# A change to a kernel

A Trainium2 kernel in raw Bass. Each change is traced through the code before it is run; then its result is given, and at the end why.

## The inputs

From the reference program:

~~~python
D_MODEL = 1024
BATCH = 1
SEQ = 512
DEPTH = 2
CHUNK = 64
Q_BLOCK = 128
HEAD_DIM = 64
N_HEADS_TOTAL = D_MODEL // HEAD_DIM
N_HEADS_B = N_HEADS_TOTAL // 4
N_HEADS_A = (N_HEADS_TOTAL - N_HEADS_B) // 2
N_HEADS_C = N_HEADS_TOTAL - N_HEADS_A - N_HEADS_B
DIFF_QK_DIM = HEAD_DIM // 2
DIFF_V_DIM = HEAD_DIM
WIDTH_A = N_HEADS_A * HEAD_DIM
WIDTH_B = N_HEADS_B * DIFF_V_DIM
WIDTH_C = N_HEADS_C * HEAD_DIM
B_QK_WIDTH = N_HEADS_B * 2 * DIFF_QK_DIM
D_MIX = WIDTH_A + WIDTH_B + WIDTH_C
IN_COLS = 3 * WIDTH_A + 2 * B_QK_WIDTH + WIDTH_B + 3 * WIDTH_C
LEFT_CHUNKS = 8
BAND = (LEFT_CHUNKS + 1) * CHUNK
REL_CLIP = 128
D_FF = 2816
NORM_EPS = 1e-6
NEG_INF = -1e30
FFN_RESIDUAL_WEIGHT = 0.5
N_META = 16
GROUP_HEAD_DIM = 64
D_MIX_2 = D_MODEL
ATTN_HEADS = 8
ATTN_HEAD_DIM = 64
D_ATTN = ATTN_HEADS * ATTN_HEAD_DIM
D_CONV = D_MIX_2 // 4
D_SC = D_MIX_2 - D_ATTN - D_CONV
CONV_KERNEL = 31
SC_KERNEL = 3
FFN_KERNEL = 3
RMS_EPS = 1e-6
LN_EPS = 1e-5
D_IN = sum(IN_SPLITS)
def setup_inputs(seed=0):
    out = dict(first_inputs(seed))
    for name, value in second_inputs(seed + 1).items():
        if name != "x":
            out[name + "_2"] = value
    return out
def setup_inputs(seed=0):
    import zlib
    import numpy as np
    out = dict(_drawn_inputs(seed))
    spreads = {}
    factors = {'diff_lambda_q1': 2.984,
     'diff_lambda_k1': 7.104,
     'a_dw_b_2': 4.28,
     'a_ln_g_2': 2.871,
     'a_ln_b_2': 8.0}
    for name, (base, spread) in spreads.items():
        noise = np.random.default_rng([zlib.crc32(name.encode()), seed]).standard_normal(out[name].shape)
        drawn = base * np.exp(spread * noise) if base else spread * noise
        out[name] = __import__('jax').numpy.asarray(drawn.astype(out[name].dtype))
    for name, factor in factors.items():
        out[name] = (out[name] * factor).astype(out[name].dtype)
    return out
~~~

## The kernel

This version passes the check below. Parts that the changes do not touch are left out, as marked.

~~~python
import math
from contextlib import ExitStack
import concourse.bass as bass
from concourse import mybir
F32 = mybir.dt.float32
F32R = mybir.dt.float32r
ALU = mybir.AluOpType
ACT = mybir.ActivationFunctionType
AX = mybir.AxisListType
P = 128
D = 1024
KD = D // P
# ... lines 13 to 17 left out
LAYERS = 2
# ... lines 19 to 188 left out
    return sum(k is not None for st in STEPS2[:step] for k in st.sums)
KIND = ["F1", "M1", "F1"] * LAYERS + ["M2", "F2"] * LAYERS
LAYER = [g // 3 for g in range(3 * LAYERS)] + [g // 2 for g in range(2 * LAYERS)]
# ... lines 192 to 211 left out
class Chain:
    def __init__(self, eng, sem):
        self.eng, self.sem = eng, sem
        self.base, self.n = 0, 0
    def __call__(self, ins):
        ins.then_inc(self.sem, 1)
        self.n += 1
        return ins
    def wait(self):
        self.eng.wait_ge(self.sem, self.base + self.n)
def program(nc, I, out):
    with ExitStack() as ctx:
        def sb(name, shape, dt=F32):
            return ctx.enter_context(nc.sbuf_tensor(name, shape, dt))
        def sem(name):
            return ctx.enter_context(nc.semaphore(name))
# ... lines 228 to 234 left out
        SS = sb("S", [P, 6, TM + META])
        S = [SS[:, i, :] for i in range(6)]
# ... lines 237 to 249 left out
        bf = sb("bf", [8, LAYERS])
        lneps = sb("lneps", [P, 1])
        nlam = sb("nlam", [P, LAYERS])
        tbias_dram = nc.dram_tensor("tbias_scratch", (LAYERS * 6, P, SEQ), F32).ap()
        rev_dram = nc.dram_tensor("rev_scratch", (LAYERS * 6, 640), F32).ap()
        ps = ctx.enter_context(nc.psum_tensor("ps", [P, 8, 512], F32))
# ... lines 256 to 337 left out
        lam_in = ab("lam_in", [P, 4, LAYERS, 32])
        lam_pr = ab("lam_pr", [P, 2, LAYERS, 32])
        lam_s = ab("lam_s", [P, 2, LAYERS])
        lam_e = ab("lam_e", [P, 2, LAYERS])
        area.close()
        def semaphores(b):
            s = Record()
            s.weights_landed = [sem(f"{b}_weights_landed{i}") for i in range(2)]
            s.weights_hi = sem(f"{b}_weights_hi")
            s.weights_split = sem(f"{b}_weights_split")
            s.granules_done = sem(f"{b}_granules_done")
            s.hidden_free = sem(f"{b}_hidden_free")
            s.gate_in = sem(f"{b}_gate_in")
            s.silu_done = sem(f"{b}_silu_done")
            s.hidden_done = sem(f"{b}_hidden_done")
            s.hidden_hi = sem(f"{b}_hidden_hi")
            s.hidden_lo = sem(f"{b}_hidden_lo")
            s.columns_out = sem(f"{b}_columns_out")
            s.scores_done = sem(f"{b}_scores_done")
            s.scores_free = sem(f"{b}_scores_free")
            s.max_done = sem(f"{b}_max_done")
            s.exp_done = sem(f"{b}_exp_done")
            s.probs_done = sem(f"{b}_probs_done")
            s.transposed = sem(f"{b}_transposed")
            s.transposed_out = sem(f"{b}_transposed_out")
            s.pv_done = sem(f"{b}_pv_done")
            s.o_hi_out = sem(f"{b}_o_hi_out")
            return s
        def edge_semaphores():
            s = Record()
            s.part_done = sem("part_done")
            s.out_free = sem("out_free")
            s.norm_sums = sem("norm_sums")
            s.norm_log = sem("norm_log")
            s.norm_made = sem("norm_made")
            s.x_new = sem("x_new")
# ... lines 374 to 380 stand in the diff
        def first_semaphores(b, s):
            s.o_lo_out = sem(f"{b}_o_lo_out")
            s.slopes = sem(f"{b}_slopes")
            s.b_act_steps = sem(f"{b}_b_act_steps")
            s.b_scaled = sem(f"{b}_b_scaled")
            s.b_hi = sem(f"{b}_b_hi")
            s.b_lo = sem(f"{b}_b_lo")
            s.dve_steps = sem(f"{b}_dve_steps")
            return s
        def second_semaphores(b, s):
            s.up_in = sem(f"{b}_up_in")
            s.last_tap = sem(f"{b}_last_tap")
            s.forget_in = sem(f"{b}_forget_in")
            s.forget_steps = sem(f"{b}_forget_steps")
            s.forget_sums = sem(f"{b}_forget_sums")
            s.forget_hi = sem(f"{b}_forget_hi")
            s.forget_lo = sem(f"{b}_forget_lo")
            s.half_done = sem(f"{b}_half_done")
            s.half_out = sem(f"{b}_half_out")
            s.sums_done = sem(f"{b}_sums_done")
            s.sums_read = sem(f"{b}_sums_read")
            s.norm_made = sem(f"{b}_norm_made")
            s.pw_done = sem(f"{b}_pw_done")
            s.inv_done = sem(f"{b}_inv_done")
            s.a_gate_in = sem(f"{b}_a_gate_in")
            s.a_gate_done = sem(f"{b}_a_gate_done")
            s.dw_taps = sem(f"{b}_dw_taps")
            s.ln_centered = sem(f"{b}_ln_centered")
            s.ln_squared = sem(f"{b}_ln_squared")
            s.ln_scaled = sem(f"{b}_ln_scaled")
            s.ln_silu = sem(f"{b}_ln_silu")
            s.a_lo = sem(f"{b}_a_lo")
            s.pw_out = sem(f"{b}_pw_out")
            s.short_done = sem(f"{b}_short_done")
            s.head_squared = sem(f"{b}_head_squared")
            s.head_scaled = sem(f"{b}_head_scaled")
            s.head_hi = sem(f"{b}_head_hi")
            s.head_lo = sem(f"{b}_head_lo")
            return s
        e = edge_semaphores()
        s_ld = [sem(f"s_ld{i}") for i in range(7)]
        s_ones = sem("s_ones")
# ... lines 423 to 428 stand in the diff
        s_round = sem("s_round")
        s_set, s_dist = sem("s_set"), sem("s_dist")
        s_ot, s_oh, s_oc, s_out = sem("s_ot"), sem("s_oh"), sem("s_oc"), sem("s_out")
        CR = 2
        b1 = Stack(
            n=1, s=first_semaphores("b1",
                                    semaphores("b1")), T=SEQ, off=META, nh=1, TW=P, NT=4, GL=2 * FFN_GRAN + MIX1_GRAN,
            evf_layer=4 * UP_ITERS, conv=False)
        b2 = Stack(
            n=2, s=second_semaphores("b2", semaphores("b2")), T=TM, off=0, nh=2, TW=88, NT=6, GL=FFN_GRAN + MIX2_GRAN,
            evf_layer=2 * UP_ITERS, conv=True)
        last = Stack(
            n=2, s=b2.s, T=LEAD + SEQ, off=META - LEAD, nh=2, TW=b2.TW, NT=b2.NT, GL=b2.GL, evf_layer=b2.evf_layer,
            conv=True)
        def stack2(l):
            return last if l == LAYERS - 1 else b2
        def halves(b):
            return [(h * b.w, b.w) for h in range(b.nh)]
        def pview(b, bank):
            return ps[:, bank:bank + b.nh, 0:b.w]
        def tview(b, ap):
            return ap.rearrange("p (h w) -> p h w", h=b.nh)
        def gain(col, l, c):
            return par[:, bass.ds(l * KD + (col + c), 1)]
        def load_raw(sp, b, g, slot, src, shape):
            sp.wait_ge(b.s.weights_split, g + 1)
            k, c = shape
            dst = raw[slot][:, 0:k * c].rearrange("p (k c) -> p k c", k=k)
            sp.dma_start(dst, src.rearrange("(k p) c -> p k c", p=P)).then_inc(b.s.weights_landed[slot], 16)
        def split_hi(act, b, g, g2, slot, n=1024, into=None):
            act.wait_ge(b.s.weights_landed[slot], 16 * g2 + 16)
            if into is None:
                act.wait_ge(b.s.granules_done, g + 1)
                into = whi[slot]
            act.activation(into[:, 0:n], raw[slot][:, 0:n], ACT.Copy).then_inc(b.s.weights_hi, 1)
        def split_lo(eng, b, g, slot, n=1024, handover=False, hi=None, lo=None):
            if handover:
                eng.wait_ge(b.s.weights_split, g + CR)
            eng.wait_ge(b.s.weights_hi, g + 1)
            hi, lo = (whi[slot], wlo[slot]) if hi is None else (hi, lo)
            eng.tensor_tensor(lo[:, 0:n], raw[slot][:, 0:n], hi[:, 0:n].bitcast(F32),
# ... lines 470 to 484 left out
            if m not in LATE[g] or (KIND[g][0] == "F" and q < 2):
                return whi[q % 2], wlo[q % 2]
            if KIND[g][0] == "F":
                c = 2 * (q - 2)
                return [t[:, c:c + 2, :].rearrange("p a t -> p (a t)") for t in (hhi, hlo)]
            j = 2 * (m - 2) + q
            t = late1 if KIND[g] == "M1" else late2
            return t[:, 2 * j, :], t[:, 2 * j + 1, :]
        def obank(g, m, o):
            if KIND[g] == "M2":
                return 2 * (m % 2) + 4 * o
            return o if KIND[g] == "M1" and m == 0 else 4 * (m % 2) + 2 * o
        def sum_bank(g, what):
            if what == "post 0":
                return 0
            n = {"post 1": 0, "pre 0": 1, "pre 1": 2}[what]
            return {"F1": (1, 3, 1), "M1": (6, 4, 6), "M2": (6, 6, 7), "F2": (6, 6, 7), None: (4, 4, 4)}[
                KIND[g] if g < NSTAGES else None][n]
        def ycols(g, h):
            t0, w = OUT[g][h]
            return OFF[g] + t0, w
        def xcols(g, h):
            t0, w = IN[g][h]
            return OFF[g] + t0, w
        def part_mm(pe, o, wh, wl, hi, lo, first, last):
            pe.matmul(o, wh, hi, start=first, stop=False)
            pe.matmul(o, wh, lo, start=False, stop=False)
            return pe.matmul(o, wl, hi, start=False, stop=last)
        def pe_post_sum(pe, g, h):
            t0, w = OUT[g][h]
            o = ps[:, sum_bank(g, "post 0") if h == 0 else sum_bank(g + 1, "post 1"), 0:w]
            if h == 0:
                pe.wait_ge(e.out_free, OUTS[g] + 3)
            pe.wait_ge(e.y_summed, ADDS[g + 1] - (2 if h == 0 and KIND[g][0] == "M" else 0))
            pe.matmul(o, ones[:, 0:P], acc[:, t0:t0 + w], start=True, stop=False)
            pe.wait_ge(e.y_squared, 8 * (g + 1) - (1 - h) * len(LATE[g]))
            pe.matmul(o, ones[:, 0:P], sq[0][:, t0:t0 + w], start=False, stop=False)
# ... lines 522 to 528 stand in the diff
                      start=True, stop=True).then_inc(e.norm_sums, 1)
        def pe_first(pe, b, g, gb, tiles, rest=()):
            def view(bank, h, apart=False):
                t0, w = IN[g][h]
                return ps[:, bank, t0:t0 + w] if b.nh == 1 and not apart else ps[:, bank + h, 0:w]
            def tile(h, n, t):
                bank, wcol, c, start, stop = t
                t0, w = IN[g][h]
                ws = slice(wcol, wcol + P)
                return part_mm(pe, view(bank, h, not stop_any), whi[n][:, ws], wlo[n][:, ws], xhi[:, c, t0:t0 + w],
                               xlo[:, c, t0:t0 + w], start, stop)
            stop_any = any(t[4] for t in tiles[2])
            for h, (t0, w) in enumerate(IN[g]):
                pe.wait_ge(e.out_free, max(OUTS[g] - 1 + h, 0))
                for p in range(4):
                    now = [(n, t) for n in range(2) for t in tiles[n] if t[2] // 2 == p]
                    pe.wait_ge(e.x_hi, 8 * g + 4 * h + p + 1)
                    for n in range(2):
                        if h == 0 and any(n == i and t is tiles[n][0] for i, t in now):
                            pe.wait_ge(b.s.weights_split, gb + n + 1 + CR)
                        for _, (bank, wcol, c, start, stop) in [i for i in now if i[0] == n]:
                            for wt in (whi, wlo):
                                pe.matmul(view(bank, h), wt[n][:, wcol:wcol + P], xhi[:, c, t0:t0 + w],
                                          start=(start and wt is whi), stop=False)
                    pe.wait_ge(e.x_lo, 8 * g + 4 * h + p + 1)
                    for n, (bank, wcol, c, start, stop) in now:
                        ins = pe.matmul(view(bank, h), whi[n][:, wcol:wcol + P], xlo[:, c, t0:t0 + w],
                                        start=False, stop=stop)
                        if h == 1 and (bank, wcol, c, start, stop) == tiles[n][-1]:
                            ins.then_inc(b.s.granules_done, 1)
                    if h == 0 and p == 1 and g > 0:
                        pe_post_sum(pe, g - 1, 1)
                if h == 0:
                    pe.wait_ge(b.s.weights_split, gb + 2 + 1 + CR)
                    if g == 0:
                        pe.wait_ge(e.x_new, 7)
                half = len(tiles[2]) // 2
# ... lines 566 to 574 left out
                if rest:
                    pe.wait_ge(e.norm_log, pre(g, h))
                for t in rest:
                    ins = tile(h, 2, t)
            ins.then_inc(b.s.granules_done, 1)
        def act_norm(act, idx, bank, dst):
            w = dst.shape[1]
            act.wait_ge(e.norm_sums, idx)
            act.activation(dst, ps[:, bank, 0:w], ACT.Ln, bias=eps[:, :], scale=1.0 / D).then_inc(e.norm_log, 1)
            act.wait_ge(e.norm_log, idx)
            act.activation(dst, dst, ACT.Exp, scale=-0.5).then_inc(e.norm_made, 1)
        def act_post_norm(act, g, h):
            t0, w = OUT[g][h]
            act_norm(act, post(g, h), sum_bank(g, "post 0") if h == 0 else sum_bank(g + 1, "post 1"),
                     bc[:, t0:t0 + w])
        def act_pre_norm(act, g, h):
            t0, w = IN[g][h]
            act_norm(act, pre(g, h), sum_bank(g, f"pre {h}"), r[:, t0:t0 + w])
        def act_x_hi(act, g, col, h, p):
            t0, w = IN[g][h]
            c0, _ = xcols(g, h)
            act.wait_ge(e.x_new, 8 * g + 4 * h + p + 1)
            for c in (2 * p, 2 * p + 1):
                ins = act.activation(xhi[:, c, t0:t0 + w], x[:, c, c0:c0 + w], ACT.Copy, scale=gain(col, LAYER[g], c))
            ins.then_inc(e.x_hi, 1)
        def act_x_square(act, g, h, p):
            c0, w = xcols(g, h)
            act.activation(y[:, 2 * p:2 * p + 2, c0:c0 + w], x[:, 2 * p:2 * p + 2, c0:c0 + w],
                           ACT.Square).then_inc(e.x_squared, 1)
        def dve_x_lo(dve, g, col, h, p):
            t0, w = IN[g][h]
            c0, _ = xcols(g, h)
            dve.wait_ge(e.x_hi, 8 * g + 4 * h + p + 1)
            for c in (2 * p, 2 * p + 1):
                ins = dve.scalar_tensor_tensor(out=xlo[:, c, t0:t0 + w], in0=x[:, c, c0:c0 + w],
                                               scalar=gain(col, LAYER[g], c),
# ... lines 611 to 625 stand in the diff
            n, done = 1, ADDS[g]
            for m in range(LATE[g][0]):
                for o in range(2):
                    if m + o == 0:
                        continue
                    pool.wait_ge(e.y_squared, 8 * g + 2 * m + o + 1)
                    pool.wait_ge(e.y_summed, done)
                    add(acc[:, 0:b.T], sq[o][:, 0:b.T])
                    done += 1
            if KIND[g][0] == "M":
                for h in range(2):
                    t0, w = OUT[g][h]
                    pool.wait_ge(e.y_squared, 8 * g + 5 + 2 * h)
                    for o in range(2):
                        pool.wait_ge(e.y_summed, done)
                        add(acc[:, t0:t0 + w], sq[o][:, t0:t0 + w])
                        done += 1
        def act_yevac(act, b, g, m, post_col):
            for o in range(2):
                c = 2 * m + o
                if c > 2:
                    act.wait_ge(e.y_summed, ADDS[g] + c - 2)
                dst = acc if c == 0 else sq[c % 2]
                act.activation(tview(b, dst[:, 0:b.T]), pview(b, obank(g, m, o)),
                               ACT.Square).then_inc(e.y_squared, 1)
            for o in range(2):
                c = 2 * m + o
                ins = act.activation(tview(b, y[:, c, OFF[g]:OFF[g] + b.T]), pview(b, obank(g, m, o)), ACT.Copy,
                                     scale=gain(post_col, LAYER[g], c))
            ins.then_inc(e.out_free, 1)
        def act_ypart(act, b, g, gb, nq, m, h, post_col):
            t0, w = OUT[g][h]
            y0, _ = ycols(g, h)
            if h == 0:
                act.wait_ge(e.part_done, PARTS[g] + LATE[g].index(m) + 1)
            else:
                act.wait_ge(b.s.granules_done, gb + nq * (m + 1) + CR)
            if KIND[g][0] == "F":
                act.wait_ge(e.y_summed, ADDS[g] + 5)
            else:
                act.wait_ge(e.y_summed, ADDS[g] + 3 + (2 * h + 2 if m == 3 else 0))
            b0, step = obank(g, m, 0) + h, obank(g, m, 1) - obank(g, m, 0)
            for o in range(2):
                ins = act.activation(sq[o][:, t0:t0 + w], ps[:, b0 + o * step, 0:w], ACT.Square)
            ins.then_inc(e.y_squared, 1)
            for o in range(2):
                c = 2 * m + o
                ins = act.activation(y[:, c, y0:y0 + w], ps[:, b0 + o * step, 0:w], ACT.Copy,
                                     scale=gain(post_col, LAYER[g], c))
            ins.then_inc(e.out_free, 1)
        def dve_edge(dve, g, ch, factor, nxt, third=None):
            for h in range(2):
                t0, w = OUT[g][h]
                c0, _ = ycols(g, h)
                dve.wait_ge(e.norm_made, post(g, h))
                dve.wait_ge(e.out_free, OUTS[g + 1] - (1 - h) * len(LATE[g]))
                def t2(p):
                    return tt[p % 2][:, 0:2 * w].rearrange("p (a t) -> p a t", a=2)
                def scaled(p):
                    ch(dve.scalar_tensor_tensor(out=t2(p), in0=y[:, 2 * p:2 * p + 2, c0:c0 + w], scalar=factor,
                                                in1=bc[:, t0:t0 + w].unsqueeze(1).to_broadcast([P, 2, w]),
                                                op0=ALU.mult, op1=ALU.mult))
                scaled(0)
                for p in range(4):
                    x2 = x[:, 2 * p:2 * p + 2, c0:c0 + w]
                    ch.wait()
                    dve.tensor_tensor(x2, x2, t2(p), ALU.add).then_inc(e.x_new, 1)
                    if p < 3:
                        scaled(p + 1)
                    if h == 0 and p == 1 and third is not None:
                        third()
                    if nxt is not None and p > 0:
                        dve_x_lo(dve, g + 1, nxt, h, p - 1)
# ... lines 699 to 706 stand in the diff
            for i, n_ in enumerate(P1):
                sp.dma_start(prow[0][16 * i:16 * i + 16, :], rows(n_)).then_inc(s_ld[0], 16)
            load_raw(sp, b, f.gb(0) + 1, 1, up_rows(0, 1), (4, PAIR))
            sp.dma_start(raw2[:, :].rearrange("p (k c) -> p k c", k=4),
                         up_rows(0, 2).rearrange("(k p) c -> p k c", p=P)).then_inc(s_raw2, 16)
            sp.dma_start(relin[:, :], I["rel_bias"].rearrange("l h r -> (l h) r")).then_inc(s_ld[3], 16)
            for i, n_ in enumerate(["diff_lambda_q1", "diff_lambda_k1", "diff_lambda_q2", "diff_lambda_k2"]):
                sp.dma_start(lam_in[:, i, :, :].rearrange("p l d -> p (l d)"),
                             I[n_].rearrange("l d -> (l d)").partition_broadcast(P)).then_inc(s_ld[4], 16)
            load_raw(sp, b, f.gb(0) + 3, 1, up_rows(0, 3), (4, PAIR))
            with nc.allow_non_contiguous_dma(reason="sixteen forget biases"):
                sp.dma_start(bf[:, :], I["b_forget_2"].rearrange("l h -> h l")).then_inc(s_ld[5], 16)
            sp.wait_ge(s_rev, 2)
            sp.dma_start(rev_dram, rev[:, :]).then_inc(s_revd, 16)
        def sp_ffn(sp, b, l, f, first=False):
            def up_rows(i, q):
                W = f.gate if q < 2 else f.up
                return W[bass.ds(l * D + (q % 2) * 512, 512), bass.ds(i * PAIR + f.upoff * (q // 2), PAIR)]
            if first:
                sp_first(sp, b, f, up_rows)
            with sp.Fori(1 if first else 0, UP_ITERS) as i:
                for q in range(4):
                    load_raw(sp, b, f.gb(l) + 4 * i + q, q % 2, up_rows(i, q), (4, PAIR))
            if first:
                sp.wait_ge(s_revd, 16)
                b0 = rev_dram[0:1, P - 1:P]
                src = bass.AP(tensor=b0.tensor, offset=b0.offset, ap=[[640, 12], [-1, P], [1, SEQ]])
                sp.dma_start(tbias_dram, src).then_inc(s_tbias, 16)
            for m in range(DOWN_PAIRS):
                for q, k in enumerate(DOWN_Q):
                    src = f.down[bass.ds(l * FF + q * 512, k * P), m * PAIR:(m + 1) * PAIR]
                    load_raw(sp, b, f.gb(l) + UP_GRAN + 6 * m + q, q % 2, src, (k, PAIR))
        def pe_up_granule(pe, b, l, f, i, q):
            g = f.gb(l) + 4 * i + q
            pe.wait_ge(b.s.weights_split, g + 1 + CR)
            first = q % 2 == 0
# ... lines 743 to 954 left out
        def dve_ffn(dve, b, g, f, ch):
# ... lines 956 to 959 left out
            def conv(i, up):
# ... lines 961 to 965 left out
                for k in (1, 0):
                    for o in range(2):
# ... lines 968 to 970 left out
                        ins = dve.scalar_tensor_tensor(out=c_, in0=S[o][:, k:k + b.T],
                                                       scalar=tap(l, k, 2 * i + o, up),
                                                       in1=c_, op0=ALU.mult, op1=ALU.add)
# ... lines 974 to 1038 left out
        def dve_out(dve, b, g, gb, qs, ch, first=2):
# ... lines 1040 to 1043 left out
            if KIND[g][1] == "1" and g + 1 < NSTAGES and KIND[g + 1][1] == "2":
                dve.wait_ge(b1.s.weights_split, LAYERS * b1.GL + CR)
# ... lines 1046 to 1054 left out
        def act_first(act):
            col = PRE[KIND_AT[0]]
            first_hi(act, 0, 0)
            act.wait_ge(s_pc, 1)
# ... lines 1059 to 1327 left out
        def dve_mix1(dve, l, ch):
# ... lines 1329 to 1355 left out
            def probabilities(u):
# ... lines 1357 to 1367 left out
                elif kind == "B":
                    ch.wait()
                    for h in range(2):
                        ins = dve.scalar_tensor_tensor(out=w[:, h, 0:n], in0=w[:, h, 0:n], scalar=inv[:, h:h + 1],
                                                       in1=w[:, 2 + h, 0:n], op0=ALU.mult, op1=ALU.add)
# ... lines 1373 to 1386 left out
            def logits(u):
# ... lines 1388 to 1395 left out
                if kind == "A":
# ... lines 1397 to 1399 left out
                    ch(dve.tensor_tensor(w[:, 0:2, 0:n], ps[:, b0:b0 + 2, 0:n], tb[:, 2 * p:2 * p + 2, SEQ - n:SEQ],
                                         ALU.add))
# ... lines 1402 to 1459 left out
        def sp_mix2(sp, l):
            for g in range(OUT2):
# ... lines 1462 to 1464 left out
                c0 = COLS2[col2(g)]
                row = l * D if c0 else l * KD * P
                load_raw(sp, b2, g2b(l) + g, g % 2, win2[bass.ds(row, D), c0:c0 + P], (8, P))
# ... lines 1468 to 1487 left out
        def pe_mix2(pe, l):
            b, s = b2, b2.s
            sub = 3 * LAYERS + 2 * l
# ... lines 1491 to 1543 left out
            def scores(u):
# ... lines 1545 to 1553 left out
                for c0, c1, x_ in parts:
                    for h in range(2):
                        a = 64 * h
                        pe.matmul(ps[:, sbank2(u, h, x_), 0:c1 - c0], m2.q[p % 2][a:a + 64, t0:t0 + P],
                                  m2.k[p % 2][a:a + 64, c0:c1], start=True, stop=False)
                for c0, c1, x_ in parts:
                    d = max(c0, n - nq)
                    for h in range(2):
                        o = ps[:, sbank2(u, h, x_), 0:c1 - c0]
                        pe.matmul(o, sel[64 * h:64 * h + FROWS, 2 * p + h:2 * p + h + 1].to_broadcast([FROWS, P]),
                                  m2.nfx[64 * h:64 * h + FROWS, c0:c1], start=False, stop=False)
                    for h in range(2):
                        o = ps[:, sbank2(u, h, x_), 0:c1 - c0]
                        ins = pe.matmul(o[:, d - c0:c1 - c0], identr[:, :], negr[:, d - (n - nq):c1 - (n - nq)],
# ... lines 1568 to 1581 left out
            def ptrans(u, h, n_step):
# ... lines 1583 to 1586 left out
                if h == 0:
                    bank, c0 = tail_bank(qb)
                    if bank == 6:
                        pe.wait_ge(s.sums_read, XE + sums_before(n_step) + 1)
                    ins = pe.transpose(ps[0:2 * META, bank, c0:c0 + P], m2.wf[u % 3][:, 0:2 * META], ident[:, :])
# ... lines 1592 to 1595 left out
            def pv(u):
# ... lines 1597 to 1602 left out
                c0 = P * max(qb - 1, 0)
                ins = pe.matmul(ps[:, 3, c0:c0 + nq], m2.v16[p % 2][:, :], m2.pt16[u % 2][:, 0:nq],
                                start=True, stop=(qb == 0))
                for t in range(qb):
                    for h in range(2):
                        ins = pe.matmul(ps[64 * h:64 * h + 64, 3, c0:c0 + nq], m2.v[p % 2][:, t, 64 * h:64 * h + 64],
# ... lines 1609 to 1685 left out
        def act_mix2(act, l):
            b, s = b2, b2.s
            sub = 3 * LAYERS + 2 * l
# ... lines 1689 to 1834 left out
        def dve_mix2(dve, l, ch):
            b, s = b2, b2.s
            sub = 3 * LAYERS + 2 * l
# ... lines 1838 to 1887 left out
            def short_conv(c, part):
# ... lines 1889 to 1891 left out
                for k in ((2,), (1,), (0,))[part]:
# ... lines 1893 to 1896 left out
                    else:
                        ch(dve.scalar_tensor_tensor(out=scc[:, :], in0=scx[:, k:k + TM], scalar=w, in1=scc[:, :],
                                                    op0=ALU.mult, op1=ALU.add))
# ... lines 1900 to 1903 left out
            def depthwise(n):
                for t, c in DW_OPS[dw_at[0]:dw_at[0] + n]:
                    w = par[:, bass.ds(l * 2 * TAPS + (PAR_DW + 2 * t + c), 1)]
                    src, dst = apad[:, c, t:t + TM], aconv[:, c, :]
                    if t == 0:
                        dve.tensor_scalar(dst, src, w, par[:, bass.ds(l * 2 + (PAR_DWB + c), 1)], ALU.mult,
                                          ALU.add).then_inc(s.dw_taps, 1)
                    else:
                        dve.wait_ge(s.dw_taps, l * len(DW_OPS) + 2 * (t - 1) + c + 1)
                        dve.scalar_tensor_tensor(out=dst, in0=src, scalar=w, in1=dst, op0=ALU.mult,
                                                 op1=ALU.add).then_inc(s.dw_taps, 1)
# ... lines 1915 to 1925 left out
            dve.tensor_scalar(m2.u, m2.u, bf[:, bass.ds(l, 1)], None, ALU.add).then_inc(s.forget_in, 1)
# ... lines 1927 to 1965 left out
            for n_step, st in enumerate(STEPS2):
# ... lines 1967 to 1984 left out
                if n_step == LN_STEP:
                    dve.wait_ge(s.sums_done, XE + SUMS2.index("mean") + 1)
                    for c in range(2):
                        a_ = tview(b, aconv[:, c, :])
                        ch(dve.scalar_tensor_tensor(out=a_, in0=pview(b, SUMS_BANK), scalar=-1.0 / 256, in1=a_,
                                                    op0=ALU.mult, op1=ALU.add))
# ... lines 1991 to 2010 left out
            assert dw_at[0] >= len(DW_OPS)
            lo(7)
            mul(3)
            lo(3)
            dve_out(dve, b, sub, g2b(l) + OUT2, OUT_Q, ch, 4)
        def pool_mix2(pool, l):
            for g in range(3, SPLIT2_DVE):
                split_lo(pool, b2, g2b(l) + g, g % 2, n_of(g), handover=(g == 3))
        KIND_AT = ["f1", "m1", "f2"] * LAYERS + ["m2", "f"] * LAYERS
        PRE = {"f1": PAR_FF1PRE, "m1": PAR_MIXPRE, "f2": PAR_FF2PRE, "m2": PAR_MIXPRE2, "f": PAR_FFPRE2}
        POST = {"f1": PAR_FF1POST, "m1": PAR_MIXPOST, "f2": PAR_FF2POST, "m2": PAR_MIXPOST2, "f": PAR_FFPOST2}
        GB = {"f1": f1.gb, "m1": mgb, "f2": f2.gb, "m2": g2b, "f": fg.gb}
        GB2 = {"f1": f1.gb2, "m1": mgb2, "f2": f2.gb2, "m2": g2b2, "f": fg.gb2}
        def rows(name):
            t = I[name]
            return t.rearrange("l (c p) -> (l c) p", p=P)
        P1 = ["ffn1_pre_g", "ffn1_post_g", "mix_pre_g", "mix_post_g", "ffn2_pre_g", "ffn2_post_g"]
        P2 = ["mix_pre_g_2", "mix_post_g_2", "ffn_pre_g_2", "ffn_post_g_2", "head_g_2"]
        P2B = ["a_dw_b_2", "a_ln_g_2", "a_ln_b_2"]
        PSIZE = [96, 106, 124, 88, 88, 88]
        PCOL = [0, 96, 202, 326, 414, 502]
        NLD_PAR = 5 + 3 + 2 + 1 + 1 + 3 + 1
        tokens = I["x"].rearrange("b (a p) d -> p (b a) d", p=P)
        def act_loads(act):
            act.dma_start(xin[:, 2:4, :], tokens[:, 2:4, :]).then_inc(s_ld[6], 16)
            for i, n_ in enumerate(P2):
                act.dma_start(prow[1][16 * i:16 * i + 16, :], rows(n_)).then_inc(s_ld[2], 16)
            for i, n_ in enumerate(P2B):
                act.dma_start(prow[1][80 + 4 * i:84 + 4 * i, :], rows(n_)).then_inc(s_ld[2], 16)
            for i in range(2):
                act.dma_start(prow[1][92:94, 64 * i:64 * i + 64], I["diff_subln_g"]).then_inc(s_ld[2], 16)
            act.dma_start(prow[1][94:106, :],
                          I["sc_conv_w_2"].rearrange("l k (c p) -> (l k c) p", p=P)).then_inc(s_ld[2], 16)
            act.dma_start(prow[2][0:124, :],
                          I["a_dw_w_2"].rearrange("l k (c p) -> (l k c) p", p=P)).then_inc(s_ld[2], 16)
            conv_rows = I["ffn_conv_w_2"].rearrange("l k (c p) -> (l k c) p", p=P)
# ... lines 2047 to 2053 stand in the diff
            pool.wait_ge(b1.s.weights_split, 2 + CR)
# ... lines 2055 to 2060 stand in the diff
            pool.wait_ge(s_set, 10)
            pool.affine_select(out=negc[:, :], in_=negc[:, :], compare_op=ALU.is_ge, fill=NEG, base=0,
                               pattern=[[-1, P]], channel_multiplier=1).then_inc(s_set, 1)
        def pool_masks(pool):
            pool.memset(ident[:, :], 0.0).then_inc(s_mask, 1)
            pool.wait_ge(s_mask, 1)
            pool.affine_select(out=ident[:, :], in_=ident[:, :], compare_op=ALU.not_equal, fill=1.0, base=0,
                               pattern=[[-1, P]], channel_multiplier=1).then_inc(s_const, 1)
            pool.iota(dist[:, :], pattern=[[-1, SEQ]], base=SEQ - P, channel_multiplier=1,
                      allow_small_or_imprecise_dtypes=True).then_inc(s_set, 1)
            pool.memset(strict[:, :], 1.0).then_inc(s_set, 1)
            pool.memset(later[:, :], 0.0).then_inc(s_set, 1)
            pool.memset(bd[:, :], 0.0).then_inc(s_set, 1)
            pool.wait_ge(s_set, 4)
            pool.affine_select(out=strict[:, :], in_=strict[:, :], compare_op=ALU.is_gt, fill=0.0, base=0,
                               pattern=[[-1, P]], channel_multiplier=1).then_inc(s_set, 1)
            pool.affine_select(out=later[:, :], in_=later[:, :], compare_op=ALU.is_gt, fill=1.0, base=0,
                               pattern=[[-1, P]], channel_multiplier=1).then_inc(s_set, 1)
            for h in range(2):
                pool.wait_ge(s_set, 6 + h)
                pool.memset(bd[64 * h:64 * h + 64, 64 * h:64 * h + 64], 1.0).then_inc(s_set, 1)
        def dve_setup(dve, ch):
            dve.memset(ones[:, :], 1.0).then_inc(s_ones, 1)
            dve.memset(eps[:, :], EPS).then_inc(s_ones, 1)
            dve.memset(lneps[:, :], LN_EPS).then_inc(s_ones, 1)
            dve.sem_inc(b1.s.weights_split, CR)
            for b in (b1, b2):
                dve.sem_inc(b.s.hidden_free, CR)
                dve.sem_inc(b.s.columns_out, CR)
                dve.sem_inc(b.s.scores_free, CR)
            dve.sem_inc(b1.s.o_lo_out, 1)
            dve.wait_ge(s_ones, 3)
            def copies(h, ps_):
                for p in ps_:
                    dve.wait_ge(s_xt, 4 * h + p + 1)
                    c0, w = xcols(0, h)
                    dve.tensor_copy(x[:, 2 * p:2 * p + 2, c0:c0 + w],
                                    ps[:, 4 * h + p, :].rearrange("p (c t) -> p c t", c=2)).then_inc(e.x_new, 1)
            col = PRE[KIND_AT[0]]
            dve.wait_ge(s_pt, 1)
            dve.tensor_copy(par[:, 0:PSIZE[0]], ps[:, 7, 0:PSIZE[0]]).then_inc(s_pc, 1)
            copies(0, range(4))
            dve_x_lo(dve, 0, col, 0, 0)
            dve_x_lo(dve, 0, col, 0, 1)
            split_lo(dve, b1, 1, 1, handover=True)
            copies(1, range(2))
            dve_x_lo(dve, 0, col, 0, 2)
            copies(1, range(2, 4))
            dve_x_lo(dve, 0, col, 0, 3)
            for p in range(4):
                dve_x_lo(dve, 0, col, 1, p)
            dve.wait_ge(s_xt, 2 * 4 + 1)
            ch(dve.tensor_copy(x[:, :, 0:META], ps[:, 1, 0:KD * META].rearrange("p (k t) -> p k t", k=KD)))
# ... lines 2114 to 2121 stand in the diff
                              ALU.mult).then_inc(s_rev, 1)
            dve.wait_ge(s_ld[4], 64)
            for i in range(2):
                ch(dve.tensor_tensor(lam_pr[:, i, :, :], lam_in[:, 2 * i, :, :], lam_in[:, 2 * i + 1, :, :], ALU.mult))
            ch.wait()
            dve.tensor_reduce(lam_s[:, :, :], lam_pr[:, :, :, :], AX.X, ALU.add).then_inc(s_lam, 1)
        def dve_constants(dve, ch):
            dve.wait_ge(s_lam, 2)
            ch(dve.tensor_tensor(nlam[:, :], lam_e[:, 1, :], lam_e[:, 0, :], ALU.subtract))
            ch.wait()
            for l in range(LAYERS):
                li = 0.8 - 0.6 * math.exp(-0.3 * l)
                ch(dve.tensor_scalar(nlam[:, l:l + 1], nlam[:, l:l + 1], -li, None, ALU.add))
            dve.wait_ge(s_pc, 2)
            for l in range(LAYERS):
                li = 0.8 - 0.6 * math.exp(-0.3 * l)
                c = PAR_SUBLN + l
                ch(dve.tensor_scalar(par[:, c:c + 1], par[:, c:c + 1], 1.0 - li, None, ALU.mult))
            ch.wait()
            dve.wait_ge(s_set, 11)
        def act_setup(act):
            act_loads(act)
            for b in (b1, b2):
                act.sem_inc(b.s.o_hi_out, 1)
                act.sem_inc(b.s.transposed_out, 1)
            act.sem_inc(b2.s.sums_read, 1)
            act.sem_inc(b2.s.half_out, 1)
            act.preload_act_table_set("natural_log_exp_and_others")
            act.wait_ge(s_ones, 3)
        def act_constants(act):
            act.wait_ge(s_const, 1)
            act.activation(identr[:, :], ident[:, :], ACT.Copy).then_inc(s_round, 1)
            for i in range(4):
                a = 32 * i
                act.activation(sel[a:a + 32, :], ident[a:a + 32, a:a + 8], ACT.Copy).then_inc(s_round, 1)
            act.wait_ge(s_set, 8)
# ... lines 2158 to 2161 left out
        def pe_setup(pe):
# ... lines 2163 to 2167 left out
            for h, ld in enumerate((s_ld[1], s_ld[6])):
                pe.wait_ge(ld, 16)
                for c in range(KD):
                    if h == 1 and c == 6:
                        pe.wait_ge(s_pc, 1)
                    for a in range(2):
                        t0 = P * (2 * (c % 2) + a)
                        ins = pe.transpose(ps[:, 4 * h + c // 2, t0:t0 + P], xin[:, 2 * h + a, P * c:P * c + P],
                                           ident[:, :])
                    if c % 2:
                        ins.then_inc(s_xt, 1)
            pe.wait_ge(s_ld[2], 16 * NLD_PAR)
            pe.wait_ge(e.x_new, 2)
            for c in range(KD):
                ins = pe.transpose(ps[:, 1, META * c:META * c + META], metain[:, P * c:P * c + P],
                                   ident[0:META, 0:META])
            ins.then_inc(s_xt, 1)
            pe.wait_ge(e.x_new, 4)
            for i in range(1, 6):
                n_ = PSIZE[i]
                c0 = PCOL[i] - PSIZE[0]
                pe.transpose(ps[:, 3, c0:c0 + n_], prow[i][0:n_, :], ident[0:n_, 0:n_]).then_inc(s_pt, 1)
        def pe_constants(pe):
            pe.wait_ge(s_set, 11)
            pe.wait_ge(s_round, 7)
            pe.wait_ge(s_ld[5], 16)
        block = ctx.enter_context(nc.Block())
        @block.sync
        def _(sp):
            for l in range(LAYERS):
                sp_ffn(sp, b1, l, f1, first=(l == 0))
                sp_mix1(sp, l)
                sp_ffn(sp, b1, l, f2)
            for l in range(LAYERS):
                sp_mix2(sp, l)
                sp_ffn(sp, b2, l, fg)
            for a in range(4):
                sp.wait_ge(s_oh, a + 1)
                sp.wait_ge(s_oc, a + 1)
                sp.dma_start(out[0, P * a:P * a + P, :], xout[:, a, :]).then_inc(s_out, 16)
# ... lines 2208 to 2223 stand in the diff
            act_first(act)
            for l in range(LAYERS):
                act_ffn(act, b1, 3 * l, f1)
                act_mix1(act, l)
                act_ffn(act, b1, 3 * l + 2, f2)
            for l in range(LAYERS):
                act_mix2(act, l)
                act_ffn(act, stack2(l), 3 * LAYERS + 2 * l + 1, fg)
            for a in range(4):
                act.wait_ge(s_ot, 2 * a + 1)
                act.activation(xout[:, a, 0:512], ps[:, 2 * a, :], ACT.Copy).then_inc(s_oh, 1)
        @block.vector
        def _(dve):
            ch = Chain(dve, b1.s.dve_steps)
            dve_setup(dve, ch)
            for l in range(LAYERS):
                dve_ffn(dve, b1, 3 * l, f1, ch)
                dve_mix1(dve, l, ch)
                dve_ffn(dve, b1, 3 * l + 2, f2, ch)
            for l in range(LAYERS):
                dve_mix2(dve, l, ch)
                dve_ffn(dve, stack2(l), 3 * LAYERS + 2 * l + 1, fg, ch)
            for a in range(4):
                dve.wait_ge(s_ot, 2 * a + 2)
                dve.tensor_copy(xout[:, a, 512:1024], ps[:, 2 * a + 1, :]).then_inc(s_oc, 1)
        @block.tensor
        def _(pe):
            pe_setup(pe)
            for l in range(LAYERS):
                pe_ffn(pe, b1, 3 * l, f1)
                pe_mix1(pe, l)
                pe_ffn(pe, b1, 3 * l + 2, f2)
            for l in range(LAYERS):
                pe_mix2(pe, l)
                pe_ffn(pe, stack2(l), 3 * LAYERS + 2 * l + 1, fg)
            pe.wait_ge(e.out_free, OUTS[NSTAGES] - 1)
# ... lines 2260 to 2290 left out
~~~

## The check

Each version is built for the chip and then run in the instruction-level simulator with its race detector on. The run must end, and the outputs must be finite and agree with the reference within bounds. A version can fail by a data race, a semaphore race, a deadlock, NaN or inf, wrong values, a read of memory that it has not written, or a refusal by the build. The simulator fills memory that was never written with NaN and refuses most reads of bytes that still belong to an earlier tile. The race detector takes semaphore waits and drains, with what follows from them, as order. Queue order serves between TensorE's matmuls and transposes, except in the row-tile case below; on another engine it does not order a compute instruction's write after an earlier compute instruction's read, whatever the distance. It also counts as data races, when nothing orders them, two engines on one PSUM bank and 32-partition quadrant, reads included; two matmuls from different row tiles of one tiling mode into one bank and quadrant; and two Pool instructions in which different Q7 cores both read or both write the same 16 partitions, the cores being counted from each operand's start partition. A wait on an engine's compute instruction covers its earlier compute instructions. Most reads of SBUF or PSUM bytes last written under another tensor's name are refused, padding included.

## Change 1, to the kernel above

~~~diff
--- before.py
+++ after.py
@@ -374,7 +374,7 @@
             s.x_hi = sem("x_hi")
             s.x_lo = sem("x_lo")
             s.x_squared = sem("x_squared")
-            s.x_summed = sem("x_summed")
+            s.x_summed = [sem(f"x_summed{h}") for h in range(2)]
             s.y_squared = sem("y_squared")
             s.y_summed = sem("y_summed")
             return s
@@ -423,6 +423,7 @@
         s_const = sem("s_const")
         s_xt, s_xc, s_pt, s_pc = sem("s_xt"), sem("s_xc"), sem("s_ptr"), sem("s_pcopy")
         s_raw2 = sem("s_raw2")
+        s_pool = sem("s_pool")
         s_rev, s_revd, s_tbias, s_mask = sem("s_rev"), sem("s_revd"), sem("s_tbias"), sem("s_mask")
         s_tb = [sem(f"s_tb{i}") for i in range(3)]
         s_lam = sem("s_lam")
@@ -522,7 +523,9 @@
             pe.matmul(o, ones[:, 0:P], sq[1][:, t0:t0 + w], start=False, stop=True).then_inc(e.norm_sums, 1)
         def pe_pre_sum(pe, g, h):
             c0, w = xcols(g, h)
-            pe.wait_ge(e.x_summed, 2 * g + h + 1)
+            pe.wait_ge(e.x_summed[h], g + 1)
+            if g == 0:
+                pe.wait_ge(s_pc, 2)
             if g > 0:
                 pe.wait_ge(e.norm_log, post(g - 1, 1))
             pe.matmul(ps[:, sum_bank(g, f"pre {h}"), 0:w], ones[:, 0:P], y[:, 0, c0:c0 + w],
@@ -611,15 +614,15 @@
                                                in1=xhi[:, c, t0:t0 + w].bitcast(F32), op0=ALU.mult,
                                                op1=ALU.subtract)
             ins.then_inc(e.x_lo, 1)
-        def dve_x_sum(dve, g, h, ch):
+        def x_sum(eng, g, h, ch):
             c0, w = xcols(g, h)
-            dve.wait_ge(e.x_squared, 8 * g + 4 * h + 4)
+            eng.wait_ge(e.x_squared, 8 * g + 4 * h + 4)
             for n in (4, 2):
                 a = y[:, 0:n, c0:c0 + w]
-                ch(dve.tensor_tensor(a, a, y[:, n:2 * n, c0:c0 + w], ALU.add))
+                ch(eng.tensor_tensor(a, a, y[:, n:2 * n, c0:c0 + w], ALU.add))
                 ch.wait()
-            dve.tensor_tensor(y[:, 0, c0:c0 + w], y[:, 0, c0:c0 + w], y[:, 1, c0:c0 + w],
-                              ALU.add).then_inc(e.x_summed, 1)
+            eng.tensor_tensor(y[:, 0, c0:c0 + w], y[:, 0, c0:c0 + w], y[:, 1, c0:c0 + w],
+                              ALU.add).then_inc(e.x_summed[h], 1)
         def pool_y(pool, b, g):
             def add(dst, src):
                 pool.tensor_tensor(dst, dst, src, ALU.add).then_inc(e.y_summed, 1)
@@ -699,8 +702,7 @@
                 if nxt is not None:
                     dve_x_lo(dve, g + 1, nxt, h, 3)
             if nxt is not None:
-                for h in range(2):
-                    dve_x_sum(dve, g + 1, h, ch)
+                x_sum(dve, g + 1, 1, ch)
         def sp_first(sp, b, f, up_rows):
             sp.dma_start(xin[:, 0:2, :], tokens[:, 0:2, :]).then_inc(s_ld[1], 16)
             load_raw(sp, b, f.gb(0), 0, up_rows(0, 0), (4, PAIR))
@@ -2047,7 +2049,7 @@
             for i in range(3):
                 act.dma_start(prow[3 + i][0:88, :], conv_rows[88 * i:88 * i + 88, :]).then_inc(s_ld[2], 16)
             act.dma_start(metain[:, :], I["meta_tokens_2"]).then_inc(s_ld[2], 16)
-        def pool_setup(pool):
+        def pool_setup(pool, ch):
             pool_masks(pool)
             pool.wait_ge(s_set, 8)
             split_lo(pool, b1, 0, 0)
@@ -2055,6 +2057,7 @@
             pool.wait_ge(b1.s.weights_hi, 3)
             pool.tensor_tensor(wlo[2][:, :], raw2[:, :], whi[2][:, :].bitcast(F32),
                                ALU.subtract).then_inc(b1.s.weights_split, 1)
+            x_sum(pool, 0, 0, ch)
             pool.wait_ge(s_dist, 1)
             pool.memset(dist[0:64, SEQ - 64:SEQ], -NEG).then_inc(s_set, 1)
             pool.memset(negc[:, :], 0.0).then_inc(s_set, 1)
@@ -2114,8 +2117,7 @@
             dve.wait_ge(s_pt, 6)
             dve.tensor_copy(par[:, PSIZE[0]:PCOL[5] + PSIZE[5]],
                             ps[:, 3, 0:PCOL[5] + PSIZE[5] - PSIZE[0]]).then_inc(s_pc, 1)
-            for h in range(2):
-                dve_x_sum(dve, 0, h, ch)
+            x_sum(dve, 0, 1, ch)
             dve.wait_ge(s_ld[3], 16)
             dve.tensor_copy(rev[:, 640 - 257:640], relin[:, ::-1]).then_inc(s_rev, 1)
             dve.tensor_scalar(rev[:, 0:640 - 257], ones[0:12, 0:640 - 257], relin[:, 256:257], None,
@@ -2208,16 +2210,23 @@
             sp.wait_ge(s_out, 64)
         @block.gpsimd
         def _(pool):
-            pool_setup(pool)
+            ch = Chain(pool, s_pool)
+            pool_setup(pool, ch)
             for l in range(LAYERS):
                 pool_y(pool, b1, l * 3)
+                x_sum(pool, l * 3 + 1, 0, ch)
                 pool_mix1(pool, l)
                 pool_y(pool, b1, l * 3 + 1)
+                x_sum(pool, l * 3 + 2, 0, ch)
                 pool_y(pool, b1, l * 3 + 2)
+                x_sum(pool, l * 3 + 3, 0, ch)
             for l in range(LAYERS):
                 pool_mix2(pool, l)
                 pool_y(pool, b2, 3 * LAYERS + 2 * l)
+                x_sum(pool, 3 * LAYERS + 2 * l + 1, 0, ch)
                 pool_y(pool, stack2(l), 3 * LAYERS + 2 * l + 1)
+                if l < LAYERS - 1:
+                    x_sum(pool, 3 * LAYERS + 2 * l + 2, 0, ch)
         @block.scalar
         def _(act):
             act_setup(act)
~~~

### Trace

1. Hunks in order.
 - `x_summed` becomes two semaphores, indexed by half.
 - A new semaphore `s_pool` is added.
 - `pe_pre_sum` waits `x_summed[h] >= g + 1`, and `s_pc >= 2` at g == 0. It touches the pre-sum banks and `y[:, 0]`.
 - `dve_x_sum` becomes `x_sum(eng, ...)`, working on `y` and incrementing `x_summed[h]`.
 - `dve_edge` keeps only half 1 of stage g+1.
 - `pool_setup` takes `ch` and sums (0, 0) after granule 2.
 - `dve_setup` keeps only (0, 1).
 - The gpsimd program makes `Chain(pool, s_pool)` and sums half 0 after each `pool_y`, except after the last.

2. Semaphore counts. On Pool, half 0 is summed for g=0 in setup. l=0 gives 1, 2, 3 and l=1 gives 4, 5, 6. In the second loop l=0 gives 3*2+0+1=7 and 8. l=1 gives 9, and the guard `l < LAYERS - 1` stops there. That is ten increments for ten stages, in order, so PE's wait `g + 1` means exactly stage g. On DVE, half 1 comes from setup and then from every `dve_edge` with `nxt` set, so g = 0..9. Each semaphore has one producing engine, and no wait can be met by the other half's increment.

3. Chain on Pool. `self.base` is 0 and each `x_sum` calls `ch` twice. First trip: the n=4 add raises `s_pool` to 1, wait 1; the n=2 add raises it to 2, wait 2; then the final add. A middle call (g=5, the sixth) waits 11 and 12; the last (g=9) waits 19 and 20. No other printed line increments `s_pool`. The GPSIMD page of the Trainium skill warns that consecutive Pool instructions are no barrier between Q7 cores; here all operands start at partition 0 and a wait stands between the dependent adds. The adds are ordered.

4. Operand legality. GpSimd gets `tensor_tensor` on `y`, which is SBUF. No PSUM operand enters. `acc` is already written by Pool adds and read by the same `ones` matmuls, so the form of producer is the same. The bytes read are written under the name `y` by `act_x_square`, four increments per half. Pool waits `x_squared >= 8*g + 4`: 4 at g=0, 44 at g=5, 76 at g=9. This was the wait DVE used for half 0.

5. Can Pool and DVE now touch the same `y` bytes? Pool works on `xcols(g+1, 0)` while DVE may be reading `ycols(g, 1)` in `scaled` or summing `xcols(g+1, 1)`. The tables IN and OUT are left out. ACT's square of half 0 already writes the whole `xcols(g+1, 0)` range of `y` once `x_new` for half 0 stands, while DVE reads half 1. An overlap there would therefore require ACT to race too, and the given kernel passes. Two IN halves that overlapped would also double-write `xhi`. Within half 0, DVE's reads of `y` end with `scaled(3)`, before the `x_new` increment of p=3, on which ACT's square hangs. Pool is behind that square.

6. When is `y` overwritten next? In an FFN stage `act_yevac` and `act_ypart` of stage g write it. ACT first runs the pre-norms, waiting `norm_sums` at `pre(g, h)`, incremented by the matmul that waited for `x_summed[h]`. A wait on that Pool instruction covers its earlier adds, so the reads of columns 2..7 are covered as well. PE's own read of `y[:, 0]` is the incrementing matmul. Closed for both halves, subject to ACT's placement of the norms in unprinted lines, which the change leaves alone.

7. PSUM order lost at g=0. F1 uses bank 3 for "pre 0" and bank 1 for "pre 1". DVE reads bank 3 in the `par` copy and bank 1 in the META copy. The old `x_summed` came after both on DVE, but Pool's sum does not. Can PE write bank 3 during the `par` copy? The added `pe.wait_ge(s_pc, 2)` is met only by that copy: increments are one in the first `par[:, 0:PSIZE[0]]` copy and one here. It covers the META copy, which is earlier on DVE. The same DVE prefix is therefore ordered as before.

8. PSUM order lost at g>0. Pool's increment follows `x_squared`, which follows `x_new` of half 0, so all DVE work up to `dve_edge`'s half 0 is covered. The remaining DVE work is half 1 of the edge and `dve_x_lo`; the printed parts read only SBUF. ACT's reads of the former output banks lie behind `norm_log` at `post(g-1, 1)`, which PE still awaits. Example: "pre 0" of F1 is bank 3, and the last M1 part (m=3, h=1) reads banks 5 and 7. M2 to F2 uses bank 6 against last part banks 3 and 7. No conflict appears.

9. Is SBUF order lost between pre 0 and pre 1? ACT formerly learned through `norm_sums` that DVE had ended edge half 1; `x_summed[0]` by itself now tells only of half 0. It writes `r[:, t0:t0+w]` of half 0, whose previous-stage DVE readers precede the edge. PE's matmuls of half 1 have their own `x_hi` and `x_lo` waits, and the third granule has `weights_split >= gb+3+CR`. Writes to `y` come after pre 1, which is DVE's. What `x_summed[0]` tells suffices for the printed uses.

10. Deadlock in setup. Pool now halts on `x_squared >= 4` before the remaining `s_set` increments, 9 to 11. It has by then split granules 0 and 2, so DVE's handover (`weights_split >= 3`) and PE's wait for 5 are met. The squares of half 0 need `x_new`, which needs `s_xt`, produced by PE setup from loads and `ident`; `ident` is made in `pool_masks`. `act_constants` waits `s_set >= 8`, given by `pool_masks`. `s_set >= 11` is awaited in `dve_constants` and `pe_constants`, whose calls are not printed. PE's new `s_pc >= 2` needs `s_pt` 6 and `s_xt` 9, both from `pe_setup`, plus `x_hi` from ACT; none waits for the pre-sum. No cycle is visible.

11. Deadlock later. After `pool_y(g)`, Pool waits for stage g+1's half 0 squares before `pool_mix1` or `pool_mix2`. Could ACT need a Pool split before squaring? `pool_mix2` starts at granule 3. ACT's hi of granule 5 needs the raw slot released by granule 3, but already hi of granule 4 needs stage granules 0..2 done by PE, which end after the half 0 sum in `pe_first`. So those come after the squares. DVE formerly waited for both halves' squares before its own mix work without hanging. The body of `pool_mix1` is left out; the printed order shows no cycle. `pool_y(g+1)` needs outputs of stage g+1, which come after its sums, so placing `x_sum` before it is the right order.

12. Build limits. Two semaphores are added, `s_pool` and one more for `x_summed`. No tensor is added. Every printed call of the renamed helper is changed.

13. Weighing. The addition tree is the same, so values should hold. The riskiest new access is PE's write of bank 3 at g=0 beside DVE's `par` copy, and `pe.wait_ge(s_pc, 2)` closes it. Next is Pool's in-place sum of `y` half 0, closed by `x_squared` before it and `x_summed[0]` after it. What remains is a hang through unprinted Pool or ACT lines. The forecast is a pass.

Verdict before the run: it passes the check (chance of passing: 86 in 100).

### Result

The version passed the check. It also gave the right result on a Trainium2 chip.

## Why change 1 passed

A near version failed with a data race:

~~~text
PsumBankConflict: PSUM bank conflict (core 0): PE WRITE(ps) and the earlier DVE READ(ps) both use PSUM bank 3, partitions 0-31, and nothing orders them: the earlier instruction is DVE instruction #31 and engine PE is only synchronized with DVE instructions through #29.
Prior Instruction I-5280 : DVE TensorCopy wait:S[s_ptr]>=6 out=[dt.float32@par_set+96:[[590, 128], [1, 494]]] in=[dt.float32@ps_set+1536:[[4096, 128], [1, 494]]]  update:S[s_pcopy]++1
[cut]
~~~

From that version to this one:

~~~diff
--- before.py
+++ after.py
@@ -525,4 +525,6 @@
             c0, w = xcols(g, h)
             pe.wait_ge(e.x_summed[h], g + 1)
+            if g == 0:
+                pe.wait_ge(s_pc, 2)
             if g > 0:
                 pe.wait_ge(e.norm_log, post(g - 1, 1))
~~~

The weak place is stage 0. F1's `sum_bank` row `(1, 3, 1)` puts "pre 0" in bank 3. DVE reads that same bank in the copy of `ps[:, 3, ...]` into `par`, which waits `s_pt` 6 and raises `s_pc` to 2. Before the change, DVE made both sums after that copy, so PE's wait on `x_summed` covered it. Now `x_sum(pool, 0, 0, ch)` raises `x_summed[0]`, and Pool waits only for ACT's four squares, not for the copy. The line that restores the order is `pe.wait_ge(s_pc, 2)` under `if g == 0`. Its second increment comes only from this copy, and it also covers the earlier META copy out of bank 1.

The near version lacks only those two lines. Its message names DVE's TensorCopy with `wait:S[s_ptr]>=6`, updating `s_pcopy`, against a PE write to bank 3, with PE ordered only through DVE #29 while the copy is #31. The write is likely the "pre 0" matmul; the message does not name it.

The deciding rule, from the check and the message, is that two engines on one bank and quadrant need an order, reads included. The Trainium skill's PSUM page says that such overlap is a hardware error; the near version on a chip is not run.

The trace in hindsight. The forecast was right. Step 7 decided it: it found bank 3 shared by the `par` copy and "pre 0", and closed it with the wait the near version lacks. Recounted: ten sums per half for g = 0 to 9, `s_pool` reaching 20, `s_set` at 8 after `pool_masks` and 11 at the end, M1's last part in banks 5 and 7.

Steps 5, 6, 8, 9, 10 and 11 rest partly on left-out lines: IN and OUT, where ACT places its squares and norms, the readers of `r`, and the bodies around `pe_first` and `pool_mix1`. Step 9's "readers precede the edge" is a guess. The pass settles the hang and race doubts for the checker; on the chip the result was right.

To carry over. When a reduction moves from one engine to another, list what its old completion semaphore also ordered by standing later on the old engine's queue, such as PSUM reads of the bank the waiter writes next. Check that each such access is still covered by some wait, first of all in setup, where the bank uses differ from the steady loop.
